# A change to a kernel

A Trainium2 kernel in raw Bass. Each change is traced through the code before it is run; then its result is given, and at the end why.

## The inputs

From the reference program:

~~~python
D_MODEL = 1024
BATCH = 1
SEQ = 2048
DEPTH = 1
SSM_WIDTH = D_MODEL // 2
SSM_GROUP = 16
SSM_GROUPS = SSM_WIDTH // SSM_GROUP
SSM_STATE = 64
SB_HEAD_DIM = 64
SB_WIDTH = D_MODEL // 2
SB_HEADS = SB_WIDTH // SB_HEAD_DIM
MIX_WIDTH = SSM_WIDTH + SB_WIDTH
IN_WIDTH = SSM_WIDTH + 3 * SB_WIDTH
Q_BLOCK = 128
MEM_LEN = 256
XA_HEADS = 4
XA_HEAD_DIM = 128
XA_WIDTH = XA_HEADS * XA_HEAD_DIM
D_FF = 4 * D_MODEL
NORM_EPS = 1e-6
DT_MIN = 1e-3
DT_MAX = 1e-1
kernel_name = "hymba_s5_stickbreaking_block"
_drawn_inputs = setup_inputs
def setup_inputs(seed: int = 0) -> dict:
    key = jax.random.key(seed)
    ks = jax.random.split(key, 32)
    def nrm(k, shape, scale):
        return jax.random.normal(k, shape, jnp.float32) * scale
    def gain(k, shape):
        return 1.0 + 0.01 * jax.random.normal(k, shape, jnp.float32)
    L = DEPTH
    n = jnp.arange(SSM_STATE, dtype=jnp.float32)
    return {
        "x": nrm(ks[0], (BATCH, SEQ, D_MODEL), 1.0),
        "mem": nrm(ks[1], (BATCH, MEM_LEN, D_MODEL), 1.0),
        "g_mix": gain(ks[2], (L, D_MODEL)),
        "w_in": nrm(ks[3], (L, D_MODEL, IN_WIDTH), D_MODEL ** -0.5),
        "ssm_a_re": -0.5 + 0.01 * jax.random.normal(ks[4], (L, SSM_GROUPS, SSM_STATE), jnp.float32),
        "ssm_a_im": jnp.pi * n + 0.01 * jax.random.normal(ks[5], (L, SSM_GROUPS, SSM_STATE), jnp.float32),
        "ssm_log_dt": jax.random.uniform(ks[6], (L, SSM_GROUPS), jnp.float32, math.log(DT_MIN), math.log(DT_MAX)),
        "ssm_b_re": nrm(ks[7], (L, SSM_GROUPS, SSM_STATE, SSM_GROUP), (2 * SSM_GROUP) ** -0.5),
        "ssm_b_im": nrm(ks[8], (L, SSM_GROUPS, SSM_STATE, SSM_GROUP), (2 * SSM_GROUP) ** -0.5),
        "ssm_c_re": nrm(ks[9], (L, SSM_GROUPS, SSM_GROUP, SSM_STATE), 0.5),
        "ssm_c_im": nrm(ks[10], (L, SSM_GROUPS, SSM_GROUP, SSM_STATE), 0.5),
        "ssm_d": nrm(ks[11], (L, SSM_WIDTH), 1.0),
        "ssm_w_glu": nrm(ks[12], (L, SSM_WIDTH, SSM_WIDTH), SSM_WIDTH ** -0.5),
        "sb_g_q": gain(ks[13], (L, SB_HEAD_DIM)),
        "sb_g_k": gain(ks[14], (L, SB_HEAD_DIM)),
        "g_out_ssm": gain(ks[15], (L, SSM_WIDTH)),
        "g_out_sb": gain(ks[16], (L, SB_WIDTH)),
        "w_out": nrm(ks[17], (L, MIX_WIDTH, D_MODEL), MIX_WIDTH ** -0.5),
        "g_xa": gain(ks[18], (L, D_MODEL)),
        "g_mem": gain(ks[19], (L, D_MODEL)),
        "xa_w_q": nrm(ks[20], (L, D_MODEL, XA_WIDTH), D_MODEL ** -0.5),
        "xa_w_kv": nrm(ks[21], (L, D_MODEL, 2 * XA_WIDTH), D_MODEL ** -0.5),
        "xa_g_q": gain(ks[22], (L, XA_HEAD_DIM)),
        "xa_g_k": gain(ks[23], (L, XA_HEAD_DIM)),
        "xa_w_o": nrm(ks[24], (L, XA_WIDTH, D_MODEL), XA_WIDTH ** -0.5),
        "g_mlp": gain(ks[25], (L, D_MODEL)),
        "w_up": nrm(ks[26], (L, D_MODEL, D_FF), D_MODEL ** -0.5),
        "w_down": nrm(ks[27], (L, D_FF, D_MODEL), D_FF ** -0.5),
    }
def setup_inputs(seed=0):
    import zlib
    import numpy as np
    out = dict(_drawn_inputs(seed))
    spreads = {}
    factors = {'g_mix': 6.438,
     'ssm_a_re': 8.0,
     'sb_g_q': 8.0,
     'sb_g_k': 8.0,
     'g_out_ssm': 8.0,
     'g_out_sb': 8.0,
     'g_xa': 8.0,
     'g_mem': 8.0,
     'xa_g_q': 8.0,
     'xa_g_k': 8.0,
     'g_mlp': 7.411}
    for name, (base, spread) in spreads.items():
        noise = np.random.default_rng([zlib.crc32(name.encode()), seed]).standard_normal(out[name].shape)
        drawn = base * np.exp(spread * noise) if base else spread * noise
        out[name] = __import__('jax').numpy.asarray(drawn.astype(out[name].dtype))
    for name, factor in factors.items():
        out[name] = (out[name] * factor).astype(out[name].dtype)
    return out
~~~

## The kernel

This version passes the check below. Parts that the changes do not touch are left out, as marked.

~~~python
import math
from contextlib import ExitStack, contextmanager
from concourse import mybir
F32 = mybir.dt.float32
F32R = mybir.dt.float32r
BF16 = mybir.dt.bfloat16
I32 = mybir.dt.int32
ALU = mybir.AluOpType
ACT = mybir.ActivationFunctionType
AX_X = mybir.AxisListType.X
P = 128
BANK = 512
# ... lines 13 to 28 left out
SUB = P // SSM_GROUP
CHUNKS = SEQ // SUB
DMA = 16
class Tally:
    def __init__(self, sem, per, lead=2):
        self.sem, self.per, self.lead = sem, per, lead
# ... lines 35 to 41 left out
    def sem(name):
        used.append(nc.alloc_semaphore(name=prefix + name))
        return used[-1]
# ... lines 45 to 49 left out
        self.eng, self.sem, self.base, self.n = eng, sem, 0, 0
# ... lines 51 to 62 left out
    for _ in range(3):
# ... lines 64 to 76 left out
        def sb(name, shape, dt=F32):
            return ctx.enter_context(nc.sbuf_tensor("p_" + name, shape, dt))
        def ps(name, shape):
            return ctx.enter_context(nc.psum_tensor("p_" + name, shape, F32))
        sem = ctx.enter_context(semaphores(nc, "p_"))
        w_hi = sb("w_hi", [P, KC, 2048], F32R)
        w_lo = sb("w_lo", [P, KC, 2048], F32R)
        ident = sb("ident", [P, P])
# ... lines 85 to 110 left out
        squared = Tally(sem("squared"), 2)
# ... lines 112 to 423 left out
    part = (n // 4 + 1) % 4
# ... lines 425 to 438 left out
def stick_breaking(nc, q_dram, k_dram, v_dram, yt_dram, ahead):
# ... lines 440 to 451 left out
    with ExitStack() as ctx:
        def sb(name, shape, dt=F32):
            return ctx.enter_context(nc.sbuf_tensor("a_" + name, shape, dt))
        sem = ctx.enter_context(semaphores(nc, "a_"))
# ... lines 456 to 460 left out
        on = [sb(f"on{b}", [P, WIDE]) for b in range(ONS)]
# ... lines 462 to 464 left out
        one = sb("one", [P, 1])
        ident = sb("ident", [P, P])
# ... lines 467 to 470 left out
        y_ps = [ctx.enter_context(nc.psum_tensor(f"a_ps_y{b}", [P, BANK], F32)) for b in range(2)]
# ... lines 472 to 481 left out
        scanned = sem("scanned")
# ... lines 483 to 487 left out
        y_copied = sem("y_copied")
        groups = [(m, t0, min(4, (s[4] - s[3]) // P - t0)) for m, s in enumerate(SLOTS)
# ... lines 490 to 503 left out
        def _(sp):
# ... lines 505 to 544 left out
        def _(pool):
# ... lines 546 to 561 left out
        def _(act):
            def sigmoids(m):
                s, a, i, k0, k1, first, last = SLOTS[m]
# ... lines 565 to 570 left out
            def copies(m):
                for g in range(first_group[m], first_group[m + 1]):
                    if by_act[g]:
                        _, t0, n = groups[g]
# ... lines 575 to 577 left out
                        act.activation(wt[m % WTS][:, t0:t0 + n, :], wt_ps[g % 2][:, 0:n * P].rearrange("p (t q) -> p t q", q=P),
                                       ACT.Copy).then_inc(copied_a, 1)
# ... lines 580 to 585 left out
        def _(dve):
# ... lines 587 to 589 left out
            dve.memset(one[:, :], 1.0).then_inc(ones_ready, 1)
# ... lines 591 to 594 left out
            def scan(m):
                s, a, i, k0, k1, first, last = SLOTS[m]
                at = SEQ - (i + 1) * P
                dve.wait_ge(sig_off, m + 1)
                if blocks_of[m] >= 2:
                    dve.wait_ge(weighed, final_slot[blocks_of[m] - 2] + 1)
                if not first:
                    dve.wait_ge(scanned, m - 1)
                dve.tensor_tensor_scan(left[a][i % 2][:, at + k0:at + k1][:, ::-1], z_ps[m % 2][:, 0:k1 - k0][:, ::-1],
                                       one[:, 0:1].to_broadcast([P, k1 - k0]),
                                       1.0 if first else left[a][i % 2][:, at + k1:at + k1 + 1],
                                       ALU.mult, ALU.bypass).then_inc(scanned, 1)
            def copies(m):
                for g in range(first_group[m], first_group[m + 1]):
                    if not by_act[g]:
                        _, t0, n = groups[g]
# ... lines 611 to 616 left out
            def copy_y(m):
                s, a, i, k0, k1, first, last = SLOTS[m]
                if last:
                    part = s * 4 + i // 4
                    dve.wait_ge(gathered, m + 1)
                    if part >= 2:
                        dve.wait_ge(y_stored[part % 2], part // 2 * 2 * DMA)
                    dve.tensor_copy(yt[a][:, part % 2, i % 4 * P:(i % 4 + 1) * P], y_ps[a][0:HEAD, 0:P]).then_inc(y_copied, 1)
# ... lines 625 to 632 left out
        def _(pe):
            pe.wait_ge(constants, 5)
            pe.wait_ge(ones_ready, 11)
            def score(m):
                s, a, i, k0, k1, first, last = SLOTS[m]
# ... lines 638 to 641 left out
                if m >= 2:
                    pe.wait_ge(scanned, m - 1)
# ... lines 644 to 659 left out
            def turn(m):
                pe.wait_ge(weighed, m + 1)
                for g in range(first_group[m], first_group[m + 1]):
                    _, t0, n = groups[g]
# ... lines 664 to 669 left out
            def gather(m):
                s, a, i, k0, k1, first, last = SLOTS[m]
                wait_copied(pe, first_group[m + 1] - 1)
                if first:
                    if i in (0, BLOCKS // 2):
                        pe.wait_ge(v_loaded[i // (BLOCKS // 2)], (s + 1) * 2 * DMA)
                    wait(pe, y_copied, 2 * (blocks_of[m] - 1) + a + 1)
# ... lines 677 to 691 left out
                if m >= GATHER_LAG:
                    gather(m - GATHER_LAG)
def ssm_scan(nc, a_re, a_im, log_dt, b_re, b_im, c_re, c_im, u_dram, y_dram):
# ... lines 695 to 701 stand in the diff
        def ps(name, shape):
            return ctx.enter_context(nc.psum_tensor("s_ps_" + name, shape, F32))
# ... lines 704 to 791 stand in the diff
                    sp.dma_start(y_dram[g * C:(g + 1) * C, :, :].rearrange("c l n -> l c n"), y[p % 2][:, i, :]
                                 ).then_inc(y_stored[p % 2], DMA)
            for b in range(2):
                sp.wait_ge(y_stored[b], PAIRS * DMA)
        @block.gpsimd
# ... lines 797 to 866 stand in the diff
            def tt(out, a, b, op):
                link(dve.tensor_tensor(out, a, b, op))
            def ts(out, a, x, op0, y_=None, op1=ALU.bypass):
# ... lines 870 to 876 stand in the diff
                ts(k, k, ROUND, ALU.subtract)
                stt(r, k, -0.693359375, ALU.mult, x, ALU.add)
                stt(r, k, 2.12194440e-4, ALU.mult, r, ALU.add)
# ... lines 880 to 882 left out
                ts(out, out, 1.0, ALU.add)
                ts(k.bitcast(I32), k, 127.0, ALU.add, 8388608.0, ALU.mult)
                tt(out, out, k, ALU.mult)
# ... lines 886 to 895 stand in the diff
            tt(num[:, 4, :], lam[:, 1, :], step, ALU.mult)
            ts(k_, num[:, 4, :], 1.0 / (2 * math.pi), ALU.mult, ROUND, ALU.add)
            ts(k_, k_, ROUND, ALU.subtract)
            stt(r_, k_, -6.28125, ALU.mult, num[:, 4, :], ALU.add)
            stt(r_, k_, -TWO_PI_MID, ALU.mult, r_, ALU.add)
            stt(r_, k_, -TWO_PI_LOW, ALU.mult, r_, ALU.add)
# ... lines 902 to 907 stand in the diff
            tt(abar[:, 0, :], e_, num[:, 9, :], ALU.mult)
            stt(abar[:, 1, :], num[:, 6, :], sgn[:, 0:1], ALU.mult, e_, ALU.mult)
            ts(num[:, 10, :], abar[:, 0, :], -1.0, ALU.add)
# ... lines 911 to 920 left out
            tt(num[:, 14, :], num[:, 10, :], num[:, 11, :], ALU.mult)
            tt(num[:, 13, :], num[:, 13, :], num[:, 14, :], ALU.subtract)
            tt(coef[:, 1, :], num[:, 13, :], num[:, 12, :], ALU.mult)
# ... lines 924 to 934 stand in the diff
                over = b[:, None, :, :].to_broadcast([P, n, 2, G])
                exchanged = b[:, ::-1, :][:, None, :, :].to_broadcast([P, n, 2, G])
                both(dve.tensor_tensor(straight, a, over, ALU.mult), dve.tensor_tensor(crossed, a, exchanged, ALU.mult))
                both(dve.tensor_tensor(out[:, :, 0, :], straight[:, :, 0, :], straight[:, :, 1, :], ALU.subtract),
                     dve.tensor_tensor(out[:, :, 1, :], crossed[:, :, 0, :], crossed[:, :, 1, :], ALU.add))
            m = 1
# ... lines 941 to 1065 stand in the diff
    ROWS = 512
    TILES = ROWS // P
    NF = SSM_WIDTH // P
# ... lines 1069 to 1071 left out
    def __init__(self, nc, ctx, x, u_dram, y_ssm_dram, d_skip, w_glu, g_ssm, g_sb, w_out):
        def sb(name, *shape):
            return ctx.enter_context(nc.sbuf_tensor("n_" + name, [P, *shape], F32))
# ... lines 1075 to 1085 left out
    def load_uy(self, sp, c, which, done):
        src, dst = ((self.u_dram, self.u), (self.y_ssm_dram, self.y))[which]
        for f in range(self.NF):
            sp.dma_start(dst[:, f, :].rearrange("p (l n) -> p l n", l=SUB),
                         src[f * P:(f + 1) * P, :, c * self.NCH:(c + 1) * self.NCH]).then_inc(done, DMA)
# ... lines 1091 to 1093 left out
    def load_weights(self, sp, n, done):
        if n < self.W_GLU:
            src = self.w_glu.rearrange("(k p) f -> p k f", p=P)[:, 2 * n:2 * n + 2, :]
        else:
            k = n - self.W_GLU
            src = self.w_out[k * P:(k + 1) * P, :].rearrange("p (o f) -> p o f", o=2)
        sp.dma_start(self.raw(n), src).then_inc(done, DMA)
    def load_first(self, sp, done):
        self.load_uy(sp, 0, 0, done)
        self.load_uy(sp, 0, 1, done)
        for src, dst in self.vectors:
            with self.nc.allow_non_contiguous_dma(reason="512 single values"):
                sp.dma_start(dst, src.rearrange("(k p) -> p k", p=P)).then_inc(done, DMA)
# ... lines 1107 to 1111 left out
def mix_heads(nc, first, yt_dram, x1_dram):
    ROWS, TILES, NF, RAW, W_GLU = first.ROWS, first.TILES, first.NF, first.RAW, first.W_GLU
    STEPS = SEQ // ROWS
    PRODUCTS = 2 * TILES
    with ExitStack() as ctx:
        def sb(name, shape, dt=F32):
            return ctx.enter_context(nc.sbuf_tensor("m_" + name, shape, dt))
        def ps(name, shape):
            return ctx.enter_context(nc.psum_tensor("m_ps_" + name, shape, F32))
        sem = ctx.enter_context(semaphores(nc, "m_"))
# ... lines 1122 to 1144 left out
        consts = sem("consts")
# ... lines 1146 to 1148 left out
        dve_link = sem("dve_link")
# ... lines 1150 to 1169 left out
        added = Tally(sem("added"), PRODUCTS)
# ... lines 1171 to 1176 left out
        def w_piece(n):
            if n < W_GLU:
                rows = slice(2 * n, 2 * n + 2)
# ... lines 1180 to 1184 left out
        def _(sp):
# ... lines 1186 to 1228 left out
        def _(pool):
# ... lines 1230 to 1247 left out
        def _(act):
# ... lines 1249 to 1355 left out
            def add(c, i, count=None):
                half, j = i // TILES, i % TILES
                if i == 0:
                    dve.wait_ge(normed.sem, normed.at(c, 1))
                if half == 0:
                    dve.wait_ge(x_loaded[j], count)
                else:
                    dve.wait_ge(added.sem, added.at(c, j + 1))
                dve.wait_ge(made.sem, made.at(c, i + 1))
                dve.scalar_tensor_tensor(xt[:, j, :], mix_ps[i % 2][:, :], norm[:, half, j:j + 1], xt[:, j, :],
                                         ALU.mult, ALU.add).then_inc(added.sem, 1)
# ... lines 1367 to 1442 left out
        def sb(name, shape, dt=F32):
            return ctx.enter_context(nc.sbuf_tensor("x_" + name, shape, dt))
        def ps(name, shape):
            return ctx.enter_context(nc.psum_tensor("x_ps_" + name, shape, F32))
        sem = ctx.enter_context(semaphores(nc, "x_"))
# ... lines 1448 to 1454 left out
        ident = sb("ident", [P, P])
# ... lines 1456 to 1483 left out
        to_ps = ps("to", [P, H, P])
# ... lines 1485 to 1487 left out
        consts = sem("consts")
        params_in = sem("params_in")
# ... lines 1490 to 1493 left out
        dve_link = sem("dve_link")
# ... lines 1495 to 1513 left out
        x_normed, h_low, qt_ready, q_normed, o_low, maxed, p_scaled, added = [
            tally(n) for n in ("x_normed", "h_low", "qt_ready", "q_normed", "o_low", "maxed", "p_scaled", "added")]
# ... lines 1516 to 1535 left out
        def pipeline(eng, stage, lags, before, link=None):
# ... lines 1537 to 1899 left out
        def sb(name, shape, dt=F32):
            return ctx.enter_context(nc.sbuf_tensor("f_" + name, shape, dt))
        def ps(name, shape):
            return ctx.enter_context(nc.psum_tensor("f_ps_" + name, shape, F32))
        sem = ctx.enter_context(semaphores(nc, "f_"))
# ... lines 1905 to 1918 left out
        ident = sb("ident", [P, P])
# ... lines 1920 to 1923 left out
        consts = sem("consts")
        g_in = sem("g_in")
        dve_link = sem("dve_link")
# ... lines 1927 to 1945 left out
        added = Tally(sem("added"), TILES)
# ... lines 1947 to 2092 left out
            def add(b, t, first, chunk):
                dve.wait_ge(down_made.sem, down_made.at(b, t + 1))
                dve.wait_ge(added.sem, added.at(b - 1, t + 1))
                dve.wait_ge(y_loaded[t], (chunk + 1) * DMA)
                dve.tensor_tensor(y[:, t, :], down_ps[t % 2][:, :], y[:, t, :], ALU.add).then_inc(added.sem, 1)
# ... lines 2098 to 2226 left out
        first = MixInputs(nc, ctx, t["x"], u, y_ssm, t["ssm_d"], t["ssm_w_glu"], t["g_out_ssm"], t["g_out_sb"], t["w_out"])
# ... lines 2228 to 2249 left out
~~~

## The check

Each version is built for the chip and then run in the instruction-level simulator with its race detector on. The run must end, and the outputs must be finite and agree with the reference within bounds. A version can fail by a data race, a semaphore race, a deadlock, NaN or inf, wrong values, a read of memory that it has not written, or a refusal by the build. The simulator fills memory that was never written with NaN and refuses most reads of bytes that still belong to an earlier tile. The race detector takes semaphore waits and drains, with what follows from them, as order. Queue order serves between TensorE's matmuls and transposes, except in the row-tile case below; on another engine it does not order a compute instruction's write after an earlier compute instruction's read, whatever the distance. It also counts as data races, when nothing orders them, two engines on one PSUM bank and 32-partition quadrant, reads included; two matmuls from different row tiles of one tiling mode into one bank and quadrant; and two Pool instructions in which different Q7 cores both read or both write the same 16 partitions, the cores being counted from each operand's start partition. A wait on an engine's compute instruction covers its earlier compute instructions. Most reads of SBUF or PSUM bytes last written under another tensor's name are refused, padding included.

## Change 1, to the kernel above

~~~diff
--- before.py
+++ after.py
@@ -695,7 +695,10 @@
     PC = SSM_STATE
     G = SSM_GROUPS
     C = SSM_GROUP
-    LEVELS = int(math.log2(CHUNKS))
+    PAIRS = G // 2
+    LO = 64
+    ROUND = 12582912.0
+    US, TS, VS, SS, RS = 3, 3, 3, 3, 3
     with ExitStack() as ctx:
         def sb(name, shape, dt=F32):
             return ctx.enter_context(nc.sbuf_tensor("s_" + name, shape, dt))
@@ -704,88 +707,105 @@
         sem = ctx.enter_context(semaphores(nc, "s_"))
         ident = sb("ident", [P, P])
         swap = sb("swap", [P, P])
+        sgn = sb("sgn", [P, 1])
         a_rows = sb("a_rows", [G, 2, 2, PC])
         lam = sb("lam", [P, 2, G])
         dt = sb("dt", [P, G])
         num = sb("num", [P, 16, G])
-        sgn = sb("sgn", [P, 1])
         abar = sb("abar", [P, 2, G])
         coef = sb("coef", [P, 2, G])
         pw = sb("pw", [P, SUB + 1, 2, G])
-        dbl = sb("dbl", [P, LEVELS, 2, G])
+        rho = sb("rho", [P, G])
+        turn8 = sb("turn8", [P, 2, G])
+        turn64 = sb("turn64", [P, 2, G])
+        turn128 = sb("turn128", [P, 2, G])
+        unit = sb("unit", [P, 4, G])
         b_in = sb("b_in", [P, 2, G, C])
         bb = sb("bb", [P, 2, G, C])
         c_rows = sb("c_rows", [P, 4, 3, PC])
         cc = sb("cc", [P, 2, G * C])
-        t_in = sb("t_in", [P, G, SUB, C])
+        scratch = sb("scratch", [P, 2, G * C])
+        cross = scratch[:, 0, :].rearrange("p (n a g) -> p n a g", a=2, g=G)
+        wide = sb("wide", [P, G * P])
+        kern = wide[0:C, :].rearrange("p (g s) -> p g s", g=G)
+        low = sb("low", [P, 2, G, LO])
+        mat_in = sb("mat_in", [P, G, P])
+        mat_in_j = sb("mat_in_j", [P, G, P])
         mat_out = sb("mat_out", [P, G, SUB + 1, C])
-        mat_in = sb("mat_in", [P, G, P])
-        kern = sb("kern", [C, G, P])
+        mat_out_j = sb("mat_out_j", [P, G, SUB * C])
+        t_in = mat_out_j[:, :, :].rearrange("p g (l c) -> p g l c", c=C)
         mat_within = sb("mat_within", [P, G, P])
-        scratch = sb("scratch", [P, G, C])
-        pool_scratch = [sb(f"pool_scratch{i}", [P, G, C]) for i in range(2)]
-        cross = scratch[:, :, :].rearrange("p g c -> p (g c)").rearrange("p (n a g) -> p n a g", a=2, g=G)
-        scratch2 = sb("scratch2", [P, G, C])
-        u = sb("u", [P, G, CHUNKS])
-        a_mat = [sb(f"a_mat{b}", [P, 2, LEVELS, P]) for b in range(4)]
-        turned_part = sb("turned_part", [P, LEVELS, P])
-        plain_part = [sb(f"plain_part{b}", [P, LEVELS, P]) for b in range(2)]
-        s = [sb(f"s{b}", [P, 2, CHUNKS]) for b in range(4)]
-        y = [sb(f"y{b}", [P, 2, CHUNKS]) for b in range(2)]
-        bank = [ps(f"bank{i}", [P, BANK]) for i in range(8)]
+        u = sb("u", [P, US, 8, CHUNKS])
+        table = [sb(f"table{i}", [P, 2, 2, CHUNKS]) for i in range(TS)]
+        part = sb("part", [P, 2, 2, 2, CHUNKS // 2])
+        tilted = [sb(f"tilted{i}", [P, 2, CHUNKS]) for i in range(2)]
+        sigma = [sb(f"sigma{i}", [P, 2, CHUNKS]) for i in range(SS)]
+        s_cos = [sb(f"s_cos{i}", [P, 2, CHUNKS]) for i in range(RS)]
+        s_sin = [sb(f"s_sin{i}", [P, 2, CHUNKS]) for i in range(RS)]
+        y = [sb(f"y{i}", [P, 2, CHUNKS]) for i in range(2)]
+        v_ps = [ps(f"v{i}", [P, BANK]) for i in range(VS)]
+        j_ps = [ps(f"j{i}", [P, BANK]) for i in range(2)]
+        y_ps = [ps(f"y{i}", [P, BANK]) for i in range(2)]
+        o_ps = ps("o", [P, BANK])
         consts = sem("consts")
         params_in = sem("params_in")
         u_in = sem("u_in")
         dve_link = sem("dve_link")
         params_turned = sem("params_turned")
-        params_read = sem("params_read")
         angles = sem("angles")
         sines = sem("sines")
-        powers = sem("powers")
         in_rows = sem("in_rows")
         out_rows = sem("out_rows")
-        out_rows_p = sem("out_rows_p")
         in_turned = sem("in_turned")
         in_copied = sem("in_copied")
         kern_made = sem("kern_made")
         kern_copied = sem("kern_copied")
+        crossed_made = sem("crossed_made")
+        crossed_copied = sem("crossed_copied")
+        low_ready = sem("low_ready")
         cleared = sem("cleared")
         within_in = sem("within_in")
-        PAIRS = G // 2
-        plain_ready = sem("plain_ready")
-        turned_ready = sem("turned_ready")
-        a_ready = sem("a_ready")
+        part_ready = sem("part_ready")
+        low_copied = sem("low_copied")
+        grown = sem("grown")
         v_made = sem("v_made")
-        term_made = [sem(f"term_made{i}") for i in range(2)]
-        s_ready = [sem(f"s_ready{i}") for i in range(2)]
+        tilted_j = sem("tilted_j")
+        tilted_v = sem("tilted_v")
+        added = sem("added")
+        scanned = sem("scanned")
+        rotated = sem("rotated")
         y_made = sem("y_made")
         y_copied = sem("y_copied")
         y_stored = [sem(f"y_stored{i}") for i in range(2)]
-        STEP = LEVELS + 1
-        POOL_POWERS = range(SUB // 2 + 1, SUB + 1)
         block = ctx.enter_context(nc.Block())
         @block.sync
         def _(sp):
-            for part, src in ((0, a_re), (1, a_im)):
+            for part_, src in ((0, a_re), (1, a_im)):
                 for copy in range(2):
-                    sp.dma_start(a_rows[:, part, copy, :], src).then_inc(params_in, DMA)
+                    sp.dma_start(a_rows[:, part_, copy, :], src).then_inc(params_in, DMA)
             sp.dma_start(dt[:, :], log_dt.partition_broadcast(P)).then_inc(params_in, DMA)
             for h, parts in ((0, (b_re, b_im)), (1, (b_im, b_re))):
                 for x in range(2):
                     sp.dma_start(b_in[h * PC:(h + 1) * PC, x, :, :], parts[x].rearrange("g p c -> p g c")
                                  ).then_inc(params_in, DMA)
-            for part, src in enumerate((c_re, c_im, c_re)):
-                sp.dma_start(c_rows[:, :, part, :], src.rearrange("(s g) c p -> (g c) s p", s=4)).then_inc(params_in, DMA)
-            for slab in range(4):
+            for part_, src in enumerate((c_re, c_im, c_re)):
+                sp.dma_start(c_rows[:, :, part_, :], src.rearrange("(s g) c p -> (g c) s p", s=4)).then_inc(params_in, DMA)
+            def load_u(slab):
+                if slab >= US:
+                    sp.wait_ge(y_made, 4 * (slab - US + 1))
                 for l in range(SUB):
-                    sp.dma_start(u[l * C:(l + 1) * C, slab * 8:(slab + 1) * 8, :],
+                    sp.dma_start(u[l * C:(l + 1) * C, slab % US, :, :],
                                  u_dram[slab * P:(slab + 1) * P, l, :].rearrange("(g c) n -> c g n", c=C)
                                  ).then_inc(u_in, DMA)
+            for slab in range(US):
+                load_u(slab)
             sp.wait_ge(kern_copied, G // 4)
             sp.wait_ge(cleared, 1)
             for l in range(SUB):
                 sp.dma_start(mat_within[l * C:(l + 1) * C, :, l * C:], kern[:, :, 0:P - l * C]).then_inc(within_in, DMA)
             for p in range(PAIRS):
+                if p == 4 * (4 - US):
+                    load_u(US)
                 sp.wait_ge(y_copied, p + 1)
                 for i in range(2):
                     g = 2 * p + i
@@ -797,70 +817,95 @@
         def _(pool):
             fill_identity(pool, ident[:, :], consts)
             pool.wait_ge(consts, 2)
-            pool.tensor_copy(swap[:, 0:PC], ident[:, PC:P]).then_inc(consts, 1)
-            pool.tensor_copy(swap[:, PC:P], ident[:, 0:PC]).then_inc(consts, 1)
             pool.memset(sgn[:, :], 1.0).then_inc(consts, 1)
-            pool.wait_ge(consts, 5)
+            pool.wait_ge(consts, 3)
             pool.memset(sgn[0:PC, :], -1.0).then_inc(consts, 1)
+            pool.wait_ge(consts, 4)
+            for x, other in ((0, 1), (1, 0)):
+                pool.tensor_tensor(swap[:, x * PC:(x + 1) * PC], ident[:, other * PC:(other + 1) * PC],
+                                   sgn[:, 0:1].to_broadcast([P, PC]), ALU.mult).then_inc(consts, 1)
+            for i in range(RS):
+                pool.memset(s_cos[i][:, :, 0:1], 0.0).then_inc(consts, 1)
+                pool.memset(s_sin[i][:, :, 0:1], 0.0).then_inc(consts, 1)
             pool.memset(mat_within[:, :, :], 0.0).then_inc(cleared, 1)
-            pool.wait_ge(powers, 1)
-            pool.wait_ge(consts, 6)
-            def make_out_rows():
-                c_of = [cc[:, x, :].rearrange("p (g c) -> p g c", c=C) for x in range(2)]
-                for n, m in enumerate(POOL_POWERS):
-                    if n:
-                        pool.wait_ge(out_rows_p, 3 * n)
-                    for x in range(2):
-                        pool.tensor_tensor(pool_scratch[x][:, :, :], c_of[x], pw[:, m, x, :, None].to_broadcast([P, G, C]),
-                                           ALU.mult).then_inc(out_rows_p, 1)
-                    pool.wait_ge(out_rows_p, 3 * n + 2)
-                    pool.tensor_tensor(mat_out[:, :, m, :], pool_scratch[0][:, :, :], pool_scratch[1][:, :, :], ALU.add
-                                       ).then_inc(out_rows_p, 1)
-            make_out_rows()
-            for g in range(G):
-                if g >= 1:
-                    pool.wait_ge(a_ready, g)
-                pool.tensor_tensor(turned_part[:, :, :], swap[:, None, :].to_broadcast([P, LEVELS, P]),
-                                   dbl[:, :, 1, g:g + 1].to_broadcast([P, LEVELS, P]), ALU.mult
-                                   ).then_inc(turned_ready, 1)
-                pool.wait_ge(turned_ready, g + 1)
-                pool.wait_ge(plain_ready, g + 1)
-                if g >= 8:
-                    pool.wait_ge(y_made, g // 2 - 3)
-                pool.tensor_tensor(a_mat[g // 2 % 4][:, g % 2, :, :], plain_part[g % 2][:, :, :], turned_part[:, :, :],
-                                   ALU.add).then_inc(a_ready, 1)
+            pool.wait_ge(consts, 6 + 2 * RS)
+            pool.wait_ge(low_ready, 1)
+            def grow(p):
+                t = table[p % TS]
+                pool.wait_ge(low_copied, p + 1)
+                if p >= TS:
+                    pool.wait_ge(rotated, 2 * (p - TS + 1))
+                    pool.wait_ge(added, p - TS + 1)
+                for level, m in enumerate((LO, 2 * LO)):
+                    pool.wait_ge(part_ready, 8 * p + 4 * level + 4)
+                    by_s, by_c = part[:, :, 0, :, 0:m], part[:, :, 1, :, 0:m]
+                    pool.tensor_tensor(t[:, 0, :, m:2 * m], by_c[:, 0, :, :], by_s[:, 1, :, :], ALU.subtract).then_inc(grown, 1)
+                    pool.tensor_tensor(t[:, 1, :, m:2 * m], by_c[:, 1, :, :], by_s[:, 0, :, :], ALU.add).then_inc(grown, 1)
+            def rotate(p):
+                pool.wait_ge(scanned, 2 * p + 2)
+                if p >= RS:
+                    pool.wait_ge(y_made, p - RS + 1)
+                t, now = table[p % TS], sigma[p % SS][:, :, 0:CHUNKS - 1]
+                pool.tensor_tensor(s_cos[p % RS][:, :, 1:CHUNKS], t[:, 0, :, 0:CHUNKS - 1], now, ALU.mult
+                                   ).then_inc(rotated, 1)
+                pool.tensor_tensor(s_sin[p % RS][:, :, 1:CHUNKS], t[:, 1, :, 0:CHUNKS - 1], now, ALU.mult
+                                   ).then_inc(rotated, 1)
+            grow(0)
+            grow(1)
+            for p in range(PAIRS):
+                rotate(p)
+                if p + 2 < PAIRS:
+                    grow(p + 2)
         @block.scalar
         def _(act):
             act.wait_ge(angles, 1)
             act.activation(num[:, 6, :], num[:, 5, :], ACT.Sin).then_inc(sines, 1)
             act.activation(num[:, 7, :], num[:, 5, :], ACT.Sin, scale=0.5).then_inc(sines, 1)
-            act.wait_ge(powers, 1)
-            act.wait_ge(consts, 2)
-            def plain(g):
-                if g >= 2:
-                    act.wait_ge(a_ready, g - 1)
-                for k in range(LEVELS):
-                    ins = act.activation(plain_part[g % 2][:, k, :], ident[:, :], ACT.Copy, scale=dbl[:, k, 0, g:g + 1])
-                ins.then_inc(plain_ready, 1)
-            plain(0)
-            plain(1)
-            for n in range(G // 4):
+            def copy_in(n):
                 act.wait_ge(in_turned, n + 1)
-                act.activation(mat_in[:, 4 * n:4 * n + 4, :], bank[4 + n % 2][:, :].rearrange("p (g s) -> p g s", g=4),
-                               ACT.Copy).then_inc(in_copied, 1)
-            plain(2)
-            plain(3)
-            plain(4)
-            plain(5)
-            for p in range(PAIRS):
-                if 2 * p + 7 < G:
-                    plain(2 * p + 6)
-                    plain(2 * p + 7)
+                groups = slice(4 * n, 4 * n + 4)
+                bank = j_ps[n % 2][:, :].rearrange("p (g s) -> p g s", g=4)
+                act.activation(mat_in[:, groups, :], bank, ACT.Copy).then_inc(in_copied, 1)
+                act.activation(mat_in_j[:, groups, 0:PC], bank[:, :, PC:P], ACT.Copy).then_inc(in_copied, 1)
+                act.activation(mat_in_j[:, groups, PC:P], bank[:, :, 0:PC], ACT.Copy, scale=-1.0).then_inc(in_copied, 1)
+            def parts(p):
+                t = table[p % TS]
+                if p >= TS:
+                    act.wait_ge(rotated, 2 * (p - TS + 1))
+                    act.wait_ge(added, p - TS + 1)
+                act.activation(t[:, :, :, 0:LO], low[:, :, 2 * p:2 * p + 2, :], ACT.Copy).then_inc(low_copied, 1)
+                for level, (m, turn) in enumerate(((LO, turn64), (2 * LO, turn128))):
+                    if 2 * p + level:
+                        act.wait_ge(grown, 4 * p + 2 * level)
+                    for i in range(2):
+                        g = 2 * p + i
+                        src = t[:, :, i, 0:m] if level else low[:, :, g, :]
+                        for by, x in ((0, 1), (1, 0)):
+                            act.activation(part[:, :, by, i, 0:m], src, ACT.Copy, scale=turn[:, x, g:g + 1]
+                                           ).then_inc(part_ready, 1)
+            def copy_y(p):
                 act.wait_ge(y_made, p + 1)
                 if p >= 2:
                     act.wait_ge(y_stored[p % 2], p // 2 * 2 * DMA)
-                act.activation(y[p % 2][:, :, :], bank[2 + p % 2][:, :].rearrange("p (g n) -> p g n", g=2),
+                act.activation(y[p % 2][:, :, :], y_ps[p % 2][:, :].rearrange("p (g n) -> p g n", g=2),
                                ACT.Copy).then_inc(y_copied, 1)
+            for n in range(G // 4):
+                copy_in(n)
+            act.wait_ge(low_ready, 1)
+            parts(0)
+            for n in range(G // 4):
+                act.wait_ge(kern_made, n + 1)
+                act.activation(kern[:, 4 * n:4 * n + 4, :], y_ps[n % 2][0:C, :].rearrange("p (g s) -> p g s", g=4),
+                               ACT.Copy).then_inc(kern_copied, 1)
+            parts(1)
+            for n in range(G // 4):
+                act.wait_ge(crossed_made, n + 1)
+                act.activation(mat_out_j[:, 4 * n:4 * n + 4, :], o_ps[:, :].rearrange("p (g s) -> p g s", g=4),
+                               ACT.Copy).then_inc(crossed_copied, 1)
+            for p in range(PAIRS):
+                if p + 2 < PAIRS:
+                    parts(p + 2)
+                copy_y(p)
         @block.vector
         def _(dve):
             link = Chain(dve, dve_link)
@@ -870,7 +915,11 @@
                 link(dve.tensor_scalar(out, a, x, y_, op0, op1))
             def stt(out, a, x, op0, b, op1):
                 link(dve.scalar_tensor_tensor(out, a, x, b, op0, op1))
-            ROUND = 12582912.0
+            def both(*instructions):
+                for ins in instructions[:-1]:
+                    ins.then_inc(dve_link, 1)
+                    link.n += 1
+                link(instructions[-1])
             def exp_of(out, x, k, r):
                 ts(x, x, -87.0, ALU.max, 88.0, ALU.min)
                 ts(k, x, 1.4426950408889634, ALU.mult, ROUND, ALU.add)
@@ -886,10 +935,10 @@
             dve.wait_ge(params_in, 12 * DMA)
             dve.wait_ge(consts, 6)
             dve.wait_ge(params_turned, 2)
-            link(dve.tensor_copy(lam[:, :, :], bank[0][:, 0:2 * G].rearrange("p (a g) -> p a g", a=2)))
+            link(dve.tensor_copy(lam[:, :, :], v_ps[0][:, 0:2 * G].rearrange("p (a g) -> p a g", a=2)))
             dve.wait_ge(params_turned, 10)
             for x in range(2):
-                ts(cc[:, x, :], bank[1 + x][:, :], sgn[:, 0:1], ALU.mult, -1.0, ALU.mult)
+                ts(cc[:, x, :], v_ps[1 + x][:, :], sgn[:, 0:1], ALU.mult, -1.0, ALU.mult)
             step, x_, k_, r_, e_ = dt[:, :], num[:, 0, :], num[:, 1, :], num[:, 2, :], num[:, 3, :]
             exp_of(num[:, 8, :], step, k_, r_)
             step = num[:, 8, :]
@@ -902,6 +951,9 @@
             dve.tensor_scalar(num[:, 5, :], r_, -3.1415925, 3.1415925, ALU.max, ALU.min).then_inc(angles, 1)
             tt(x_, lam[:, 0, :], step, ALU.mult)
             exp_of(e_, x_, k_, r_)
+            tt(rho[:, :], e_, e_, ALU.mult)
+            tt(rho[:, :], rho[:, :], rho[:, :], ALU.mult)
+            tt(rho[:, :], rho[:, :], rho[:, :], ALU.mult)
             dve.wait_ge(sines, 2)
             tt(num[:, 9, :], num[:, 7, :], num[:, 7, :], ALU.mult)
             ts(num[:, 9, :], num[:, 9, :], -2.0, ALU.mult, 1.0, ALU.add)
@@ -924,11 +976,6 @@
             link(dve.memset(pw[:, 0, 0, :], 1.0))
             link(dve.memset(pw[:, 0, 1, :], 0.0))
             link(dve.tensor_copy(pw[:, 1, :, :], abar[:, :, :]))
-            def both(*instructions):
-                for ins in instructions[:-1]:
-                    ins.then_inc(dve_link, 1)
-                    link.n += 1
-                link(instructions[-1])
             def complex_product(out, a, b, n):
                 straight = cross[:, 0:n, :, :]
                 crossed = cross[:, n:2 * n, :, :]
@@ -941,125 +988,173 @@
             while m < SUB:
                 complex_product(pw[:, m + 1:2 * m + 1, :, :], pw[:, 1:m + 1, :, :], pw[:, m, :, :], m)
                 m *= 2
-            link(dve.tensor_copy(dbl[:, 0, 0, :], pw[:, SUB, 0, :]))
-            ts(dbl[:, 0, 1, :], pw[:, SUB, 1, :], -1.0, ALU.mult)
-            for k in range(1, LEVELS):
-                complex_product(dbl[:, k:k + 1, :, :], dbl[:, k - 1:k, :, :], dbl[:, k - 1, :, :], 1)
-            dve.engine_nop().then_inc(powers, 1)
             def by_group(x):
                 return x[:, :, None].to_broadcast([P, G, C])
             def pair_of_products(a, x, b, y_):
-                both(dve.tensor_tensor(scratch[:, :, :], a, by_group(x), ALU.mult),
-                     dve.tensor_tensor(scratch2[:, :, :], b, by_group(y_), ALU.mult))
-            pair_of_products(b_in[:, 0, :, :], coef[:, 0, :], b_in[:, 1, :, :], coef[:, 1, :])
-            tt(bb[:, 0, :, :], scratch[:, :, :], scratch2[:, :, :], ALU.add)
-            pair_of_products(b_in[:, 1, :, :], coef[:, 0, :], b_in[:, 0, :, :], coef[:, 1, :])
-            tt(bb[:, 1, :, :], scratch[:, :, :], scratch2[:, :, :], ALU.subtract)
-            for l in range(SUB):
-                pair_of_products(bb[:, 0, :, :], pw[:, SUB - 1 - l, 0, :], bb[:, 1, :, :], pw[:, SUB - 1 - l, 1, :])
-                tt(t_in[:, :, l, :], scratch[:, :, :], scratch2[:, :, :], ALU.add)
-            dve.engine_nop().then_inc(in_rows, 1)
+                s0, s1 = [scratch[:, i, :].rearrange("p (g c) -> p g c", c=C) for i in range(2)]
+                both(dve.tensor_tensor(s0, a, by_group(x), ALU.mult), dve.tensor_tensor(s1, b, by_group(y_), ALU.mult))
+                return s0, s1
+            s0, s1 = pair_of_products(b_in[:, 0, :, :], coef[:, 0, :], b_in[:, 1, :, :], coef[:, 1, :])
+            tt(bb[:, 0, :, :], s0, s1, ALU.add)
+            s0, s1 = pair_of_products(b_in[:, 1, :, :], coef[:, 0, :], b_in[:, 0, :, :], coef[:, 1, :])
+            tt(bb[:, 1, :, :], s0, s1, ALU.subtract)
+            wide4 = wide[:, :].rearrange("p (g l c) -> p g l c", g=G, c=C)
+            def by_power(powers, x):
+                return powers[:, :, x, :].rearrange("p l g -> p g l")[:, :, :, None].to_broadcast([P, G, SUB, C])
+            def by_row(rows):
+                return rows[:, :, None, :].to_broadcast([P, G, SUB, C])
+            down = pw[:, 0:SUB, :, :][:, ::-1, :, :]
+            both(dve.tensor_tensor(t_in, by_row(bb[:, 0, :, :]), by_power(down, 0), ALU.mult),
+                 dve.tensor_tensor(wide4, by_row(bb[:, 1, :, :]), by_power(down, 1), ALU.mult))
+            dve.tensor_tensor(t_in, t_in, wide4, ALU.add).then_inc(in_rows, 1)
+            def normalise(v, n, shape):
+                t = wide[:, 0:3 * n * G].rearrange("p (x g n) -> p x g n", x=3, g=G)
+                both(dve.tensor_tensor(t[:, 0, :, :], v[:, 0, :, :], v[:, 0, :, :], ALU.mult),
+                     dve.tensor_tensor(t[:, 1, :, :], v[:, 1, :, :], v[:, 1, :, :], ALU.mult))
+                tt(t[:, 2, :, :], t[:, 0, :, :], t[:, 1, :, :], ALU.add)
+                ts(t[:, 2, :, :], t[:, 2, :, :], -0.5, ALU.mult, 1.5, ALU.add)
+                both(dve.tensor_tensor(v[:, 0, :, :], v[:, 0, :, :], t[:, 2, :, :], ALU.mult),
+                     dve.tensor_tensor(v[:, 1, :, :], v[:, 1, :, :], t[:, 2, :, :], ALU.mult))
+            def squared(out, v):
+                both(dve.tensor_tensor(unit[:, 0, :], v[:, 0, :], v[:, 0, :], ALU.mult),
+                     dve.tensor_tensor(unit[:, 1, :], v[:, 1, :], v[:, 1, :], ALU.mult),
+                     dve.scalar_tensor_tensor(unit[:, 2, :], v[:, 0, :], 2.0, v[:, 1, :], ALU.mult, ALU.mult))
+                both(dve.tensor_tensor(out[:, 0, :], unit[:, 0, :], unit[:, 1, :], ALU.subtract),
+                     dve.tensor_copy(out[:, 1, :], unit[:, 2, :]))
+            def one(v):
+                return v[:, :, :, None]
+            dve.wait_ge(in_rows, 1)
+            both(dve.tensor_copy(turn8[:, 0, :], num[:, 9, :]), dve.tensor_copy(turn8[:, 1, :], num[:, 6, :]))
+            for _ in range(3):
+                squared(turn8, turn8)
+            normalise(one(turn8), 1, None)
+            link(dve.tensor_copy(low[:, :, :, 0], turn8[:, :, :]))
+            m = 1
+            while m < LO:
+                first, last = low[:, :, :, 0:m], low[:, :, :, m - 1:m]
+                straight, crossed = [wide[:, i * 2 * G * m:(i + 1) * 2 * G * m].rearrange("p (a g n) -> p a g n", a=2, g=G)
+                                     for i in range(2)]
+                both(dve.tensor_tensor(straight, first, last[:, 0:1, :, :].to_broadcast([P, 2, G, m]), ALU.mult),
+                     dve.tensor_tensor(crossed, first, last[:, 1:2, :, :].to_broadcast([P, 2, G, m]), ALU.mult))
+                both(dve.tensor_tensor(low[:, 0, :, m:2 * m], straight[:, 0, :, :], crossed[:, 1, :, :], ALU.subtract),
+                     dve.tensor_tensor(low[:, 1, :, m:2 * m], straight[:, 1, :, :], crossed[:, 0, :, :], ALU.add))
+                m *= 2
+                if m == 16:
+                    normalise(low[:, :, :, 0:m], m, None)
+            link(dve.tensor_copy(turn64[:, :, :], low[:, :, :, LO - 1]))
+            normalise(one(turn64), 1, None)
+            squared(turn128, turn64)
+            normalise(one(turn128), 1, None)
+            dve.engine_nop().then_inc(low_ready, 1)
+            dve.wait_ge(in_turned, G // 4)
             c_of = [cc[:, x, :].rearrange("p (g c) -> p g c", c=C) for x in range(2)]
-            for m in range(POOL_POWERS[0]):
-                pair_of_products(c_of[0], pw[:, m, 0, :], c_of[1], pw[:, m, 1, :])
-                tt(mat_out[:, :, m, :], scratch[:, :, :], scratch2[:, :, :], ALU.add)
-            dve.engine_nop().then_inc(out_rows, 1)
-            for n in range(G // 4):
-                dve.wait_ge(kern_made, n + 1)
-                dve.tensor_copy(kern[:, 4 * n:4 * n + 4, :], bank[6 + n % 2][0:C, :].rearrange("p (g s) -> p g s", g=4)
-                                ).then_inc(kern_copied, 1)
-            for b in range(4):
-                link(dve.memset(s[b][:, :, 0:1], 0.0))
-            def take_v(p):
+            above = pw[:, 1:SUB + 1, :, :]
+            both(dve.tensor_copy(mat_out[:, :, 0, :], c_of[0]),
+                 dve.tensor_tensor(mat_out[:, :, 1:, :], by_row(c_of[0]), by_power(above, 0), ALU.mult),
+                 dve.tensor_tensor(wide4, by_row(c_of[1]), by_power(above, 1), ALU.mult))
+            dve.tensor_tensor(mat_out[:, :, 1:, :], mat_out[:, :, 1:, :], wide4, ALU.add).then_inc(out_rows, 1)
+            def two(bank):
+                return bank[:, :].rearrange("p (g n) -> p g n", g=2)
+            def tilt(p):
+                t = table[p % TS]
                 dve.wait_ge(v_made, p + 1)
-                if p >= 4:
-                    dve.wait_ge(y_made, p - 3)
-                dve.tensor_copy(s[p % 4][:, :, 1:CHUNKS],
-                                bank[p % 2][:, :].rearrange("p (g n) -> p g n", g=2)[:, :, 0:CHUNKS - 1]
-                                ).then_inc(s_ready[p % 2], 1)
-            def add_term(p, k):
-                d = 1 << k
-                dve.wait_ge(term_made[p % 2], p // 2 * LEVELS + k + 1)
-                dve.wait_ge(s_ready[p % 2], p // 2 * STEP + k + 1)
-                dve.tensor_tensor(s[p % 4][:, :, d:], s[p % 4][:, :, d:],
-                                  bank[p % 2][:, :].rearrange("p (g n) -> p g n", g=2)[:, :, 0:CHUNKS - d],
-                                  ALU.add).then_inc(s_ready[p % 2], 1)
-            for q in range(PAIRS // 2):
-                take_v(2 * q)
-                take_v(2 * q + 1)
-                for k in range(LEVELS):
-                    add_term(2 * q, k)
-                    add_term(2 * q + 1, k)
+                dve.wait_ge(grown, 4 * p + 4)
+                if p >= 2:
+                    dve.wait_ge(added, p - 1)
+                dve.tensor_tensor(tilted[p % 2][:, :, :], two(j_ps[p % 2]), t[:, 1, :, :], ALU.mult).then_inc(tilted_j, 1)
+                dve.tensor_tensor(two(v_ps[p % VS]), two(v_ps[p % VS]), t[:, 0, :, :], ALU.mult).then_inc(tilted_v, 1)
+            def add(p):
+                dve.wait_ge(tilted_j, p + 1)
+                dve.wait_ge(tilted_v, p + 1)
+                dve.tensor_tensor(two(v_ps[p % VS]), two(v_ps[p % VS]), tilted[p % 2][:, :, :], ALU.add).then_inc(added, 1)
+            def scan(p):
+                dve.wait_ge(added, p + 1)
+                if p >= SS:
+                    dve.wait_ge(rotated, 2 * (p - SS + 1))
+                for i in range(2):
+                    g = 2 * p + i
+                    dve.tensor_tensor_scan(sigma[p % SS][:, i, :], rho[:, g:g + 1].to_broadcast([P, CHUNKS]),
+                                           v_ps[p % VS][:, i * CHUNKS:(i + 1) * CHUNKS], 0.0, ALU.mult, ALU.add
+                                           ).then_inc(scanned, 1)
+            for p in range(PAIRS + 1):
+                if p < PAIRS:
+                    tilt(p)
+                if p >= 1:
+                    scan(p - 1)
+                if p < PAIRS:
+                    add(p)
         @block.tensor
         def _(pe):
             pe.wait_ge(consts, 2)
             pe.wait_ge(params_in, 12 * DMA)
-            for part in range(2):
-                pe.transpose(bank[0][:, part * G:(part + 1) * G], a_rows[:, part, :, :].rearrange("g a p -> g (a p)"),
+            for part_ in range(2):
+                pe.transpose(v_ps[0][:, part_ * G:(part_ + 1) * G], a_rows[:, part_, :, :].rearrange("g a p -> g (a p)"),
                              ident[0:G, 0:G]).then_inc(params_turned, 1)
             for x in range(2):
                 for slab in range(4):
-                    pe.transpose(bank[1 + x][:, slab * P:(slab + 1) * P],
+                    pe.transpose(v_ps[1 + x][:, slab * P:(slab + 1) * P],
                                  c_rows[:, slab, x:x + 2, :].rearrange("q a p -> q (a p)"), ident[:, :]
                                  ).then_inc(params_turned, 1)
             pe.wait_ge(in_rows, 1)
             for n in range(G // 4):
                 if n >= 2:
-                    pe.wait_ge(in_copied, n - 1)
+                    pe.wait_ge(in_copied, 3 * (n - 1))
                 for i in range(4):
-                    mm = pe.transpose(bank[4 + n % 2][:, i * P:(i + 1) * P],
+                    mm = pe.transpose(j_ps[n % 2][:, i * P:(i + 1) * P],
                                       t_in[:, 4 * n + i, :, :].rearrange("p l c -> p (l c)"), ident[:, :])
                 mm.then_inc(in_turned, 1)
+            def make_v(p):
+                if p == 0:
+                    pe.wait_ge(in_copied, 3 * G // 4)
+                if p % 4 == 0:
+                    pe.wait_ge(u_in, (p // 4 + 1) * SUB * DMA)
+                if p >= 2:
+                    pe.wait_ge(tilted_j, p - 1)
+                if p >= VS:
+                    pe.wait_ge(scanned, 2 * (p - VS + 1))
+                for mat, bank in ((mat_in_j, j_ps[p % 2]), (mat_in, v_ps[p % VS])):
+                    for i in range(2):
+                        g = 2 * p + i
+                        mm = pe.matmul(bank[:, i * CHUNKS:(i + 1) * CHUNKS], mat[:, g, :], u[:, p // 4 % US, g % 8, :],
+                                       start=True, stop=True)
+                mm.then_inc(v_made, 1)
+            def make_y(p):
+                pe.wait_ge(rotated, 2 * p + 2)
+                if p >= 2:
+                    pe.wait_ge(y_copied, p - 1)
+                for i in range(2):
+                    g = 2 * p + i
+                    out = y_ps[p % 2][:, i * CHUNKS:(i + 1) * CHUNKS]
+                    pe.matmul(out, mat_within[:, g, :], u[:, p // 4 % US, g % 8, :], start=True, stop=False)
+                    pe.matmul(out, mat_out[:, g, 1:SUB + 1, :].rearrange("p l c -> p (l c)"), s_cos[p % RS][:, i, :],
+                              start=False, stop=False)
+                    mm = pe.matmul(out, mat_out_j[:, g, :], s_sin[p % RS][:, i, :], start=False, stop=True)
+                mm.then_inc(y_made, 1)
+            make_v(0)
+            make_v(1)
             pe.wait_ge(out_rows, 1)
-            pe.wait_ge(out_rows_p, 3 * len(POOL_POWERS))
             for n in range(G // 4):
                 if n >= 2:
                     pe.wait_ge(kern_copied, n - 1)
                 for i in range(4):
-                    mm = pe.matmul(bank[6 + n % 2][0:C, i * P:(i + 1) * P], bb[:, 0, 4 * n + i, :],
+                    mm = pe.matmul(y_ps[n % 2][0:C, i * P:(i + 1) * P], bb[:, 0, 4 * n + i, :],
                                    mat_out[:, 4 * n + i, 0:SUB, :].rearrange("p l c -> p (l c)"), start=True, stop=True)
                 mm.then_inc(kern_made, 1)
-            pe.wait_ge(in_copied, G // 4)
-            pe.wait_ge(u_in, 4 * SUB * DMA)
-            def make_v(p):
-                if p >= 2:
-                    pe.wait_ge(s_ready[p % 2], p // 2 * STEP)
-                for i in range(2):
-                    g = 2 * p + i
-                    mm = pe.matmul(bank[p % 2][:, i * CHUNKS:(i + 1) * CHUNKS], mat_in[:, g, :], u[:, g, :],
-                                   start=True, stop=True)
-                mm.then_inc(v_made, 1)
-            def make_term(p, k):
-                d = 1 << k
-                pe.wait_ge(s_ready[p % 2], p // 2 * STEP + k + 1)
-                pe.wait_ge(a_ready, 2 * p + 2)
-                for i in range(2):
-                    mm = pe.matmul(bank[p % 2][:, i * CHUNKS:(i + 1) * CHUNKS - d], a_mat[p % 4][:, i, k, :],
-                                   s[p % 4][:, i, 0:CHUNKS - d], start=True, stop=True)
-                mm.then_inc(term_made[p % 2], 1)
-            def make_y(p):
-                pe.wait_ge(s_ready[p % 2], (p // 2 + 1) * STEP)
-                if p >= 2:
-                    pe.wait_ge(y_copied, p - 1)
-                pe.wait_ge(within_in, SUB * DMA)
-                for i in range(2):
-                    g = 2 * p + i
-                    out = bank[2 + p % 2][:, i * CHUNKS:(i + 1) * CHUNKS]
-                    pe.matmul(out, mat_within[:, g, :], u[:, g, :], start=True, stop=False)
-                    mm = pe.matmul(out, mat_out[:, g, 1:SUB + 1, :].rearrange("p l c -> p (l c)"), s[p % 4][:, i, :],
-                                   start=False, stop=True)
-                mm.then_inc(y_made, 1)
-            for q in range(PAIRS // 2):
-                make_v(2 * q)
-                make_v(2 * q + 1)
-                if q >= 1:
-                    make_y(2 * q - 2)
-                    make_y(2 * q - 1)
-                for k in range(LEVELS):
-                    make_term(2 * q, k)
-                    make_term(2 * q + 1, k)
-            make_y(PAIRS - 2)
-            make_y(PAIRS - 1)
+            for n in range(G // 4):
+                if n >= 1:
+                    pe.wait_ge(crossed_copied, n)
+                mm = pe.matmul(o_ps[:, :].rearrange("p (g l c) -> p g l c", g=4, c=C), swap[:, :], mat_out[:, 4 * n:4 * n + 4, 1:SUB + 1, :],
+                               start=True, stop=True)
+                mm.then_inc(crossed_made, 1)
+            pe.wait_ge(kern_copied, G // 4)
+            pe.wait_ge(crossed_copied, G // 4)
+            for p in range(PAIRS):
+                if p == 0:
+                    make_v(2)
+                    pe.wait_ge(within_in, SUB * DMA)
+                elif p + 2 < PAIRS:
+                    make_v(p + 2)
+                make_y(p)
 TWO_PI_MID = 0.0019350051879882812
 TWO_PI_LOW = 2 * math.pi - 6.28125 - TWO_PI_MID
 class MixInputs:
~~~

### Trace

1. Hunks in order.
   - Constants: `LEVELS` goes; `PAIRS=16`, `LO=64`, `ROUND`, and ring sizes `US, TS, VS, SS, RS` of 3 come.
   - Buffers: `a_mat`, `dbl`, `s` go. `wide`, `low`, `mat_in_j`, `mat_out_j`, `table`, `part`, `tilted`, `sigma`, `s_cos`, `s_sin` come; `u` becomes three slabs. PSUM is `v_ps`, `j_ps`, `y_ps`, `o_ps`.
   - SP: `load_u(slab)`, three at once and the fourth behind `y_made`.
   - Pool: signed `swap`, zeroed first columns, `grow`, `rotate`.
   - ACT: `copy_in`, `parts`, kernel copies, crossed copies, `copy_y`.
   - DVE: `rho`, unit-angle tables, `t_in` and `mat_out` in wide operations, then tilt, add, scan.
   - PE: two products per pair in `make_v`, crossed outputs, three products in `make_y`.

2. Does SBUF fit? Bytes per partition: ident through `unit` 8,708 (sgn at 4); b_in and bb 8,192; c_rows 3,072; cc and scratch 8,192; wide and low 32,768; mat_in and mat_in_j 32,768; mat_out 18,432; mat_out_j and mat_within 32,768; u 24,576; table 12,288; part 4,096; tilted 4,096; sigma, s_cos, s_sin 18,432; y 4,096. The sum is 212,484, or 212,512 with sgn padded to 32. The Trainium skill's SBUF page gives about 208 KiB usable, 212,992. It fits by a few hundred bytes if no outer tensor is live. PSUM is 3+2+2+1 = 8 banks.

3. `consts`: identity gives 2, sgn memset 3, its lower half 4, two swaps 6, six memsets 12. Pool waits 3, 4 and `6 + 2*RS` = 12. DVE waits 6, past both sgn writes. PE reads `swap` only after `out_rows`, which DVE signals after that wait. Counts agree.

4. Is the sign algebra right? `sgn` is -1 on partitions 0–63. `swap` as stationary gives rows 0–63 = mat_out rows 64–127 and rows 64–127 = minus rows 0–63. `mat_in_j` has columns (im, -re), so j·sin + v·cos is v times the conjugate rotation. `low[...,0]` is w, hence table[n] = w^(n+1); the scan with rho = e^8 and rotation by table[n] into column n+1 gives the incoming state. `s_cos` against mat_out plus `s_sin` against mat_out_j is the rotated state. The values hold.

5. Table building: doubling at m=32 uses 2·2·32·32 = 4,096 elements of `wide`, exactly its width. `normalise` at 16 uses 1,536. `kern` is a view of `wide`; ACT writes it after `kern_made`, hence after `out_rows` and the last DVE use. `mat_out_j` is overwritten from `t_in` only after all transposes (`in_turned` 8 precedes). Views keep one tensor name.

6. `parts` and `grow`. p=0: ACT low copy, four parts (4), Pool writes 64:128, grown 2; ACT then waits 2, which also covers its own low copy through Pool's `low_copied` wait. Four more parts give 8, grown 4. p=1 level 0 waits grown 4. p=3 waits rotated 2 and added 1 before reusing table 0. p=15 waits rotated 26 and added 13. No WAR gap there.

7. Deadlock? DVE order is tilt 0, add 0, tilt 1, scan 0, add 1, tilt 2. Tilt 1 needs grown 8, which Pool makes before rotate 0; tilt 2 needs grown 12, made after rotate 0, which needs scanned 2 from scan 0. PE's make_v(3) waits scanned 2 and make_y(0) rotated 2. The last, make_y(15), needs scanned 32. SP issues slab 3 at p=4, after y_made 4; make_v(12) runs at PE's p=10. No cycle appears.

8. PSUM handover: transposes wait `3*(n-1)`, and make_v(0) waits 24, so both j banks are drained. v bank reuse waits on scans, j reuse on `tilted_j`, y reuse on `kern_copied` 8 and `y_copied`. `o_ps` waits each copy. DVE's tilt and add each take one PSUM input.

9. The input slabs. SP runs `for slab in range(US): load_u(slab)`, with eight DMAs each and `.then_inc(u_in, DMA)`, no wait between. Thus 24 DMAs, worth 384, are in flight on one semaphore. The removed line was `pe.wait_ge(u_in, 4 * SUB * DMA)`, 512, the total of every load, which no subset could meet. The new line is `pe.wait_ge(u_in, (p // 4 + 1) * SUB * DMA)`: 128 at p=0, 256 at p=4, 384 at p=8, 512 at p=12.

10. Can 128 be reached without slab 0 being complete? Slabs 1 and 2 contribute up to 256 more to the same semaphore. The Trainium skill's DMA page says completion is not FIFO per issuing engine, and that two DMAs in flight sharing a semaphore let later completions fill an earlier count. Seven slab 0 DMAs and one slab 1 DMA make 128, and make_v(0) then reads `u[:, 0, 0, :]` with one 16-partition strip possibly missing.

11. Does something else order slab 0 before make_v(0)? PE has waited on `consts`, `params_in` 192, `in_rows` and `in_copied`. The `params_in` DMAs were issued earlier and say nothing about `u_in`. `in_rows` and `in_copied` come from compute engines that never touch u. The wait at 256 has the same hole with slab 2. At 384, slab 3 may already be in flight, since SP issues it after y_made 4, while PE reaches p=8 at its loop trip 6; 512 is a full total.

12. Contrast `y_stored`: one semaphore per parity, waited for everything issued so far, so its partial counts are exact. `within_in` is waited at its full 128. Only `u_in` is partial.

13. Ranking: arithmetic, space, bank use and progress close. The partial wait on `u_in` does not close on any line, and exists from the first pair. It is a count that different increments can meet; the data race on u follows from it. The forecast is a semaphore race, with some room for a checker that credits queue order between these DMAs.

Verdict before the run: it fails with a semaphore race (chance of passing: 24 in 100).

### Result

The version failed with a semaphore race.

~~~text
SemaphoreRace: PE (I-4088) waits for semaphore $102 s_u_in >= 128, which can be met by SP (I-2927) (incremented it to 16), SP (I-2928) (incremented it to 32), SP (I-2929) (incremented it to 48), SP (I-2930) (incremented it to 64), SP (I-2931) (incremented it to 80), SP (I-2932) (incremented it to 96), SP (I-2933) (incremented it to 112), SP (I-2934) (incremented it to 128) and also by SP (I-2943) (incremented it to 272), SP (I-2944) (incremented it to 288), SP (I-2945) (incremented it to 304), SP (I-2946) (incremented it to 320), SP (I-2947) (incremented it to 336), SP (I-2948) (incremented it to 352), SP (I-2949) (incremented it to 368), SP (I-2950) (incremented it to 384): on hardware the wait may pass after either.
~~~

## Trying a fix

Steps 9 and 10 found it: PE's wait on `s_u_in` for 128 counts SP I-2927 to I-2934, slab 0, while the listed I-2943 to I-2950, eight later loads and so slab 2, can supply the same count. Each slab needs a semaphore that only its own eight DMAs raise.

~~~diff
--- before.py
+++ after.py
@@ -750,5 +750,5 @@
         consts = sem("consts")
         params_in = sem("params_in")
-        u_in = sem("u_in")
+        u_in = [sem(f"u_in{i}") for i in range(4)]
         dve_link = sem("dve_link")
         params_turned = sem("params_turned")
@@ -797,5 +797,5 @@
                     sp.dma_start(u[l * C:(l + 1) * C, slab % US, :, :],
                                  u_dram[slab * P:(slab + 1) * P, l, :].rearrange("(g c) n -> c g n", c=C)
-                                 ).then_inc(u_in, DMA)
+                                 ).then_inc(u_in[slab], DMA)
             for slab in range(US):
                 load_u(slab)
@@ -1108,5 +1108,5 @@
                     pe.wait_ge(in_copied, 3 * G // 4)
                 if p % 4 == 0:
-                    pe.wait_ge(u_in, (p // 4 + 1) * SUB * DMA)
+                    pe.wait_ge(u_in[p // 4], SUB * DMA)
                 if p >= 2:
                     pe.wait_ge(tilted_j, p - 1)
~~~

Each wait now asks for 128 on a semaphore whose eight increments of 16 total exactly 128, so every load of the slab must land. Slab 3 still waits for `y_made` 4 before it overwrites slab 0. Three more semaphores are needed, and SBUF and PSUM are unchanged. The counts of the rings, `params_in`, `within_in` and `y_stored` recount cleanly. What remains is a hidden data race or a value error in the new rotation tables. Chance of passing: 85 in 100.

The patched version passed the check.

The run confirms that the waits on `u_in` were the only fault this check saw; the patched version was not run on a chip. The patch cures it: each slab's wait is the whole of what its semaphore is given, and no wait between loads is added. It gives up three semaphores and no overlap, and slabs 0 to 2 are still issued together. No other printed wait needs mending.

## Why change 1 failed

Before the change, `pe.wait_ge(u_in, 4 * SUB * DMA)` asked for every load. After it, the first wait asks for 128 while three slabs worth 384 can be in flight on `u_in`. A wait for part of what DMAs give a semaphore is safe only if every increment it does not count is ordered after the wait or after the increments that it counts. Slab 2's loads are issued with no wait between, so they are ordered after neither. The Trainium skill's DMA page gives the hazard: with two DMAs in flight on one semaphore, the later one's early engine completions can fill the count of the earlier. A chip would be harmed too, by the DMA page: the matmul could take stale or unwritten parts of `u` (not run).

The trace in hindsight. The forecast was right. Steps 9 and 10 decided it; step 9 holds, and so does the hole that step 10 finds. Step 10 takes its example from slab 1, while the message lists slab 2's increments; the mechanism is the same. Its picture of one whole strip missing after a whole slab 1 load is too coarse for a chip. By the DMA page, each of these loads runs on 16 engines, since its slowest dimension is 16, and an engine's increment lands only after that engine's earlier writes. What can be missing is a lagging engine's share of slab 0, while the other engines' slab 1 increments fill the count. Recounted: 212,484 bytes in step 2, `consts` 12 in step 3, 4,096 elements of `wide` in step 5, rotated 26 and added 13 in step 6. Step 2 rested on a condition, "if no outer tensor is live", that left-out lines decide. The kernel was built and simulated, so the space doubt is settled. The patched version, changed only in `u_in`, settles the doubts on progress and values for the simulator.

To carry over. When a wait for the total of all DMAs on a semaphore becomes a staged wait for part of them, check that every increment which the wait does not count is ordered after the wait, or after the increments that it counts.
